# A change to a kernel

A Trainium2 kernel in raw Bass. Each change is traced through the code before it is run; then its result is given, and at the end why.

## The inputs

From the reference program:

~~~python
D_MODEL = 1024
BATCH = 1
SEQ = 512
DEPTH = 1
DEC_BATCH = 1
DEC_SEQ = 2048
PAST_LEN = 128
MIX_WIDTH = D_MODEL
FOURIER_WIDTH = D_MODEL // 2
N_FOURIER_GROUPS = 4
FOURIER_GROUP = FOURIER_WIDTH // N_FOURIER_GROUPS
HEAD_DIM = 64
N_HEADS = (MIX_WIDTH - FOURIER_WIDTH) // HEAD_DIM
N_KV_HEADS = 2
Q_PER_KV = N_HEADS // N_KV_HEADS
ATTN_WIDTH = N_HEADS * HEAD_DIM
KV_WIDTH = N_KV_HEADS * HEAD_DIM
IN_WIDTH = FOURIER_WIDTH + ATTN_WIDTH + 2 * KV_WIDTH
WINDOW = 128
BLOCK = 128
D_FF = 4 * D_MODEL
LN_EPS = 1e-5
DEEPNORM_ALPHA = (2.0 * DEPTH) ** 0.25
DEEPNORM_BETA = (8.0 * DEPTH) ** -0.25
NEG_BIG = -1e30
kernel_name = 'hymba_fnet_swa_alibi_deepnorm_encoder'
_drawn_inputs = setup_inputs
def setup_inputs(seed: int = 0) -> dict:
    key = jax.random.key(seed)
    ks = jax.random.split(key, 16)
    f32 = jnp.float32
    nrm = lambda k, shape, s: jax.random.normal(k, shape, f32) * s
    return {
        'x_prompt': nrm(ks[0], (BATCH, SEQ, D_MODEL), 1.0),
        'x_sample': nrm(ks[1], (DEC_BATCH, DEC_SEQ, D_MODEL), 1.0),
        'ln_emb_g': 1.0 + nrm(ks[2], (D_MODEL,), 0.02),
        'ln_emb_b': nrm(ks[3], (D_MODEL,), 0.02),
        'w_in': nrm(ks[4], (DEPTH, D_MODEL, IN_WIDTH), D_MODEL ** -0.5),
        'w_fourier': nrm(ks[5], (DEPTH, N_FOURIER_GROUPS, FOURIER_GROUP, FOURIER_GROUP), FOURIER_GROUP ** -0.5),
        'sink_logits': nrm(ks[6], (DEPTH, N_HEADS), 0.5),
        'w_out': nrm(ks[7], (DEPTH, MIX_WIDTH, D_MODEL), DEEPNORM_BETA * MIX_WIDTH ** -0.5),
        'ln_mix_g': 1.0 + nrm(ks[8], (DEPTH, D_MODEL), 0.02),
        'ln_mix_b': nrm(ks[9], (DEPTH, D_MODEL), 0.02),
        'w_ff1': nrm(ks[10], (DEPTH, D_MODEL, D_FF), D_MODEL ** -0.5),
        'w_ff2': nrm(ks[11], (DEPTH, D_FF, D_MODEL), DEEPNORM_BETA * D_FF ** -0.5),
        'ln_ffn_g': 1.0 + nrm(ks[12], (DEPTH, D_MODEL), 0.02),
        'ln_ffn_b': nrm(ks[13], (DEPTH, D_MODEL), 0.02),
    }
def setup_inputs(seed=0):
    import zlib
    import numpy as np
    out = dict(_drawn_inputs(seed))
    spreads = {}
    factors = {'ln_emb_b': 2.796,
     'sink_logits': 8.0,
     'ln_mix_g': 7.653,
     'ln_mix_b': 7.287,
     'ln_ffn_g': 8.284,
     'ln_ffn_b': 7.924}
    for name, (base, spread) in spreads.items():
        noise = np.random.default_rng([zlib.crc32(name.encode()), seed]).standard_normal(out[name].shape)
        drawn = base * np.exp(spread * noise) if base else spread * noise
        out[name] = __import__('jax').numpy.asarray(drawn.astype(out[name].dtype))
    for name, factor in factors.items():
        out[name] = (out[name] * factor).astype(out[name].dtype)
    return out
~~~

## The kernel

This version passes the check below. Parts that the changes do not touch are left out, as marked.

~~~python
import itertools
import math
from contextlib import ExitStack
import numpy as np
import concourse.bass as bass
from concourse import mybir
F32 = mybir.dt.float32
F32R = mybir.dt.float32r
ACT = mybir.ActivationFunctionType
ALU = mybir.AluOpType
P = 128
D = 1024
KT = D // P
SEQS = ((0, 512), (512, 2048))
TOK = sum(s for _, s in SEQS)
GRP = 512
NG = TOK // GRP
TPG = GRP // P
NT = TOK // P
FOUR = 512
NFG = 4
HD = 64
NH = 8
NKV = 2
QPK = NH // NKV
IN_W = FOUR + NH * HD + 2 * NKV * HD
KROW = FOUR + NH * HD
VROW = KROW + NKV * HD
UNITS = IN_W // P
FF = 4 * D
EPS = 1e-5
ALPHA = 2.0 ** 0.25
QSCALE = -1.0 / math.sqrt(HD)
BIG = 1e30
UP_GROUPS = ((0, 512), (1024, 384), (1792, 384))
UP_ORDER = (("P1", "A11", "B11"), ("P6", "S2", "T2"), ("P2", "A12", "B21"), ("P5", "S1", "T1"), ("P7", "S3", "T3"),
            ("P4", "A22", "T4"), ("P3", "S4", "B22"))
DOWN_ORDER = (("P1", "A11", "B11"), ("P6", "S2", "T2"), ("P2", "A12", "B21"), ("P7", "S3", "T3"), ("P5", "S1", "T1"),
              ("P4", "A22", "T4"), ("P3", "S4", "B22"))
H_ORDER = ("A11", "A12", "A22", "S1", "S2", "S3", "S4")
T_ORDER = ("T1", "T3", "T4", "T2")
X_SLOT = {b: j for j, (_, _, b) in enumerate(UP_ORDER)}
def first_pair(g):
    return sum(half // P for _, half in UP_GROUPS[:g])
def pair_of(q):
    g = max(g for g in range(len(UP_GROUPS)) if first_pair(g) <= q)
    return g, q - first_pair(g)
def split_mm(tensor, out, w_hi, w_lo, m_hi, m_lo, first, last, again=False):
# ... lines 49 to 54 stand in the diff
        if not last:
            ctx.callback(self.release)
    def release(self):
        if self.used:
            self.nc.clear_and_free_semaphores(self.used)
            self.nc.all_engine_barrier()
    def sb(self, name, shape, dt=F32):
        return self.ctx.enter_context(self.nc.sbuf_tensor(f"{self.phase}_{name}", shape, dt))
    def ps(self, name, shape):
        return self.ctx.enter_context(self.nc.psum_tensor(f"{self.phase}_{name}", shape, F32))
    def sem(self, name):
        self.used.append(self.nc.alloc_semaphore(f"{self.phase}_{name}"))
        return self.used[-1]
    def sems(self, name, n):
        return [self.sem(f"{name}{i}") for i in range(n)]
def embed_project(nc, x, ln_g, ln_b, w_in, ident, ident_d, xn_d, proj_d, w2_d, t_d, load_mixing, load_first_unit):
    FC = 3 * P
    REST = IN_W - FC
    with ExitStack() as ctx:
        al = Phase(nc, ctx, "a")
        gain = al.sb("gain", [P, D])
        shift = al.sb("shift", [P, D])
        w_raw = al.sb("w_raw", [P, 4 * IN_W])
        w_hi = al.sb("w_hi", [P, KT, IN_W], F32R)
        w_lo = al.sb("w_lo", [P, KT, IN_W], F32R)
        x_in = al.sb("x_in", [P, TPG, D])
        x_nrm = al.sb("x_nrm", [P, TPG, D])
        xg = al.sb("xg", [P, 2, D])
        stats = al.sb("stats", [P, TPG, 2, 6])
        mv = al.sb("mv", [P, TPG, 2])
        var_eps = al.sb("var_eps", [P, TPG])
        rstd = al.sb("rstd", [P, TPG])
        mhalf = al.sb("mhalf", [P, TPG])
        eps = al.sb("eps", [P, TPG])
        xt_hi = al.sb("xt_hi", [P, KT, GRP], F32R)
        xt_lo = al.sb("xt_lo", [P, KT, GRP], F32R)
        stage = al.sb("stage", [P, 4, GRP])
        bank = al.ps("bank", [P, 8, 512])
        const_in, mhalf_set = al.sem("const_in"), al.sem("mhalf_set")
        w_first = [w_raw[:, k * FC:(k + 1) * FC] for k in range(KT)]
        w_rest = [w_raw[:, at:at + REST] for at in (KT * FC, KT * FC + REST, 0, REST, 2 * REST)]
        WR = len(w_rest)
        w_first_ld, w_rest_ld = al.sems("w_first_ld", KT), al.sems("w_rest_ld", WR)
        w_hi_done, w_split = al.sem("w_hi_done"), al.sem("w_split")
        x_ld, x_free = al.sems("x_ld", TPG), al.sem("x_free")
# ... lines 100 to 106 left out
        quad = w_raw[:, 0:2 * 4 * 512].rearrange("p (s b c) -> p s b c", s=2, b=4)
# ... lines 108 to 112 left out
        def _(sp):
            for k in range(KT):
                sp.dma_start(w_first[k], w_in[k * P:(k + 1) * P, 0:FC]).then_inc(w_first_ld[k], 16)
                if k == 4:
                    sp.dma_start(gain[:], ln_g.partition_broadcast(P)).then_inc(const_in, 16)
                    sp.dma_start(shift[:], ln_b.partition_broadcast(P)).then_inc(const_in, 16)
                    sp.dma_start(ident[:], ident_d).then_inc(const_in, 16)
# ... lines 120 to 195 left out
        def _(dve):
# ... lines 197 to 237 left out
            def xt_lows(g):
                for k in range(KT):
                    dve.wait_ge(xt_hi_done, g * KT + k + 1)
                    dve.tensor_tensor(xt_lo[:, k, :], bank[:, k, :], xt_hi[:, k, :].bitcast(F32),
# ... lines 242 to 263 left out
        def _(act):
# ... lines 265 to 277 left out
            def body(g, first):
# ... lines 279 to 281 left out
                for k in range(KT):
                    act.wait_ge(turned, g * KT + KT + k + 1)
                    act.copy(xt_hi[:, k, :], bank[:, k, :]).then_inc(xt_hi_done, 1)
# ... lines 285 to 287 left out
                for m in range(UNITS):
# ... lines 289 to 291 left out
                    act.mul(stage[:, m % 4, :], bank[:, m % 8, :], QSCALE if is_q else 1.0
# ... lines 293 to 297 left out
        def _(pe):
            pe.sem_inc(turned, KT)
            pe.wait_ge(const_in, 48)
            def body(g, first):
                if first:
                    for j in range(TPG):
                        pe.wait_ge(xn_ready, j + 1)
                        for k in range(KT):
                            mm = pe.transpose(bank[:, k, j * P:(j + 1) * P], x_nrm[:, j, k * P:(k + 1) * P],
                                              ident[:])
                            if j == TPG - 1:
                                mm.then_inc(turned, 1)
                else:
                    pe.wait_ge(xn_ready, g * TPG + TPG)
                    for k in range(KT):
                        pe.wait_ge(stage_done, g * UNITS + (k + 9 if k < UNITS - 8 else k + 1))
                        for j in range(TPG):
                            mm = pe.transpose(bank[:, k, j * P:(j + 1) * P], x_nrm[:, j, k * P:(k + 1) * P],
                                              ident[:])
                        mm.then_inc(turned, 1)
                for m in range(UNITS):
                    out = bank[:, m % 8, :]
# ... lines 320 to 333 left out
def fourier(nc, proj_d, mixing, u_first_ld, vt_raw, k_raw, q_raw, table_ds, heads_d, load_keys_values, load_queries):
# ... lines 335 to 340 left out
    with ExitStack() as ctx:
# ... lines 342 to 345 left out
        t_raw = [*(k_raw[:].rearrange("p v t -> p (v t)")[:, s * WIDE:(s + 1) * WIDE] for s in range(2)), vt_raw]
# ... lines 347 to 364 left out
        bank = al.ps("bank", [P, 8, 512])
# ... lines 366 to 433 left out
        def _(dve):
# ... lines 435 to 475 left out
            def table_low(i):
                hi, lo, raw = table(i)
                dve.wait_ge(t_hi_done, i + 1)
                dve.tensor_tensor(lo, raw, hi.bitcast(F32), ALU.subtract).then_inc(t_split, 1)
# ... lines 480 to 482 left out
            def z_low_of(n, j):
                z = 4 * n + j
                dve.wait_ge(z_hi_done, z + 1)
                dve.tensor_tensor(z_lo[:, j, :], bank[:, z % 3, :], z_hi[:, j, :].bitcast(F32),
                                  ALU.subtract).then_inc(z_split, 1)
            def combine(n, odd):
# ... lines 489 to 496 left out
                for i in range(len(groups)):
                    end0, o, sin = bias[:, n, i, odd:odd + 1], i * size, sine[:, odd, i, :]
                    if odd:
                        cos = bank[:, 6, i * q:i * q + q]
# ... lines 501 to 504 left out
                    for b, at, c, w in () if odd else even_chunks(job, i):
                        end = min(c + w, q + 1)
                        dve.scalar_tensor_tensor(out[:, slot, o + 2 * c:o + 2 * end - 1:2],
                                                 bank[:, b, at:at + end - c], end0, sin[:, c:end], ALU.add,
# ... lines 509 to 511 left out
                        last = dve.scalar_tensor_tensor(out[:, slot, top:top - 2 * (end - a) + 1:-2],
                                                        bank[:, b, at + a - c:at + end - c], end0, sin[:, a:end],
# ... lines 514 to 518 left out
            for i in range(2):
                dve.wait_ge(ab_hi_done, i + 1)
                dve.tensor_tensor(ab_lo[:, i, :], bank[:, 6 + i, :], ab_hi[:, i, :].bitcast(F32), ALU.subtract
# ... lines 522 to 549 left out
        def _(act):
# ... lines 551 to 558 left out
            def table_high(n):
                hi, lo, raw = table(n)
                act.wait_ge(t_ld[n % 3], 16 * (n // 3 + 1))
                act.copy(hi, raw).then_inc(t_hi_done, 1)
            def z_high(n, odd):
                for j in (2, 3) if odd else (0, 1):
                    z = 4 * n + j
                    act.wait_ge(z_done, z + 1)
                    act.copy(z_hi[:, j, :], bank[:, z % 3, :]).then_inc(z_hi_done, 1)
            def copy_bias(n):
                count = len(units[n][1])
                act.wait_ge(ends_mixed, n + 1)
                act.mul(bias[:, n, 0:count, :].rearrange("p g e -> p (g e)"), bank[:, 7, 0:2 * count],
                        1.0 / math.sqrt(SEQS[units[n][0]][1])).then_inc(bias_done, 1)
            def copy_sine(n, odd):
# ... lines 574 to 578 left out
                act.copy(sines(n)[:, odd, :, 0:q], bank[:, 7 if odd else 5, 0:len(groups) * q].rearrange(
                    "p (g t) -> p g t", t=q)).then_inc(sine_done, 1)
            for i in range(2):
                act.wait_ge(ab_done, i + 1)
                act.copy(ab_hi[:, i, :], bank[:, 6 + i, :]).then_inc(ab_hi_done, 1)
# ... lines 584 to 606 left out
        def _(pe):
            def mix_ends(n):
# ... lines 609 to 613 left out
                for i, g in enumerate(groups):
                    cols = slice(g * P, (g + 1) * P)
                    mm = split_mm(pe, bank[:, 7, 2 * i:2 * i + 2], ab_hi[:, 0, cols], ab_lo[:, 0, cols],
                                  ends_hi[:, n, i, :], ends_lo[:, n, i, :], True, True)
                mm.then_inc(ends_mixed, 1)
            def channels(n, odd):
# ... lines 620 to 623 left out
                for kind in (2, 3) if odd else (0, 1):
# ... lines 625 to 627 left out
                    for i in range(4):
# ... lines 629 to 631 left out
                        mm = split_mm(pe, bank[:, z % 3, s0], f_hi[:, n % 2, kind, s0], f_lo[:, n % 2, kind, s0],
                                      ab_hi[:, part, cols], ab_lo[:, part, cols], True, True)
                    mm.then_inc(z_done, 1)
            def positions(n, odd):
# ... lines 636 to 643 left out
                for j in range(len(groups)):
# ... lines 645 to 651 left out
                    for i, (b, at, kind, c, w) in order:
# ... lines 653 to 656 left out
                        mm = split_mm(pe, bank[:, b, at:at + w], z_hi[:, kind, d0:d0 + P], z_lo[:, kind, d0:d0 + P],
# ... lines 658 to 660 left out
            for i in range(2):
                pe.matmul(bank[:, 6 + i, :], chan[:, i, :], wf.rearrange("p g d -> p (g d)"), start=True, stop=True
# ... lines 663 to 674 left out
def attend(nc, bias_d, ident, operands, load_queries, heads_d, load_w_out, load_first_heads):
    AHEAD = {"scores": 6, "bias": 5, "exp": 4, "turn": 3, "high": 2, "rest": 1, "values": 0}
# ... lines 677 to 679 left out
    with ExitStack() as ctx:
        al = Phase(nc, ctx, "c")
        k_raw, vt_raw, q_raw, snk, k_ld, v_ld, q_ld, snk_in = operands
# ... lines 683 to 699 left out
        tr = al.ps("tr", [P, 4, P])
# ... lines 701 to 842 left out
        def _(act):
# ... lines 844 to 863 left out
            def outputs(b, s):
                act.wait_ge(tr_done, b + 1)
                wait(act, ot_st[s], (b - s) * 8)
                act.copy(ot[:, s, :, :], tr[:]).then_inc(ot_done, 1)
# ... lines 868 to 870 left out
                        work(*now)
            def before(b, s, h, nxt):
                later = not (isinstance(b, int) and b == 0)
                if h == 4:
                    sinks(b, s)
                if h == 6 and later:
                    outputs(b - 1, 1 - s)
            steps(act, step, before)
            outputs(NB - 1, (NB - 1) % 2)
        @block.tensor
        def _(pe):
            def scores(b, s, h, kbs):
                w = len(kbs) * P
                wait(pe, biased, b * NH + h - 1)
                if h == 0:
                    pe.wait_ge(q_split, b + 1)
                out, keys = sc[:, h % 2, 0:w], bass.ds((b + (kbs[0] - 1)) * P, w)
                pe.matmul(out, qs[:, s, h, :], kb[:, h // QPK, keys], start=True, stop=False)
                pe.matmul(out, qs[:, s, h, :], ka[:, h // QPK, keys], start=False, stop=True
                          ).then_inc(sc_done, 1)
            def turn(b, s, h, kbs):
                wait(pe, p_t_done, b * NH + (h - PT_BACK[h] + 1))
                pe.wait_ge(exp_done, b * NH + h + 1)
                for i in range(len(kbs)):
                    mm = pe.transpose(pt[:, PT_BANK[h], i * P:(i + 1) * P], prob[:, h % 4, i * P:(i + 1) * P],
                                      ident[:])
                mm.then_inc(pt_done, 1)
            def values(b, s, h, kbs):
                if h == 0:
                    wait(pe, o_nrm_done, b - 1)
                pe.wait_ge(p_t_done, b * NH + h + 1)
                for i, kb_ in enumerate(kbs):
                    mm = pe.matmul(pv[:, s, h, :], p_t[:, h % 4, i * P:(i + 1) * P],
                                   v_rows[:, bass.ds(b + (kb_ - 1), 1), h // QPK, :], start=i == 0,
                                   stop=i == len(kbs) - 1)
                mm.then_inc(pv_done, 1)
            def outputs(b, s):
                wait(pe, ot_done, b)
                pe.wait_ge(o_nrm_done, b + 1)
                flat = o_nrm[:, s, :, :].rearrange("p h d -> p (h d)")
                for i in range(4):
                    mm = pe.transpose(tr[:, i, :], flat[:, i * P:(i + 1) * P], ident[:])
                mm.then_inc(tr_done, 1)
            pe.wait_ge(v_ld, 16)
            for i in range(NG):
                for j in range(TPG):
# ... lines 917 to 922 stand in the diff
                for stage, work in (("scores", scores), ("turn", turn), ("values", values)):
                    if (now := at(stage, b, s, h, kbs, nxt)):
                        work(*now)
            def before(b, s, h, nxt):
                if h == 5 and not (isinstance(b, int) and b == 0):
                    outputs(b - 1, 1 - s)
            steps(pe, step, before)
            outputs(NB - 1, (NB - 1) % 2)
def shape_constants():
    out = {"ident": np.eye(P, dtype=np.float32)}
    turn = 2 * np.pi * (np.outer(np.arange(P), np.arange(P)) % P) / P
    out["chan"] = np.stack([np.cos(turn), np.sin(turn)], axis=1).astype(np.float64) / math.sqrt(P)
    for i, (_, n) in enumerate(SEQS):
        q = n // 4
        s = np.arange(1, q + 1)[:, None]
        even, odd = 2 * np.arange(q + 2)[None, :], 2 * np.arange(q)[None, :] + 1
        half_row = np.where(s == q, 0.5, 1.0) / math.sqrt(n)
        def arg(t):
            return 2 * np.pi * (s * t % n) / n
        out[f"table{i}"] = np.concatenate([np.cos(arg(even)) * (even <= n // 2), np.sin(arg(odd)), np.cos(arg(odd)),
                                           np.sin(arg(even[:, :q]))], 1) * half_row
    rel = np.arange(3 * P)[None, :] - P - np.arange(P)[:, None]
    slope = 2.0 ** (-8.0 * (np.arange(NH) + 1) / NH)
    dist = np.abs(rel)
    out["bias"] = np.where(dist[:, None, :] <= P, slope[None, :, None] * dist[:, None, :], BIG)
    return {k: v.astype(np.float32) for k, v in out.items()}
def mix_rows(n):
    g, q, half = pair_of(n // 2)[0], pair_of(n // 2)[1], n % 2
    tok0 = UP_GROUPS[g][0] + half * UP_GROUPS[g][1] + q * P
    return slice(tok0, tok0 + P)
def mix_out(nc, xn_d, heads_d, ln_g, ln_b, ident, place, place2, w_ld, x1_d, xb_d, first_tiles, load_x_first,
            load_w_first):
    with ExitStack() as ctx:
        al = Phase(nc, ctx, "d")
        gain, shift, b12 = place2[:, 0:D], place2[:, D:2 * D], place2[:, 2 * D:2 * D + 4 * P]
        yg = place2[:, 2 * D + 4 * P:4 * D + 4 * P].rearrange("p (s c) -> p s c", s=2)
        eps = al.sb("eps", [P, 1])
        mhalf = al.sb("mhalf", [P, 1])
        w_hi = al.sb("w_hi", [P, KT, D], F32R)
        w_lo = al.sb("w_lo", [P, KT, D], F32R)
        h_raw, xn, h_ld, xn_ld = first_tiles
        h_hi = al.sb("h_hi", [P, 2, KT, P], F32R)
        h_lo = al.sb("h_lo", [P, 2, KT, P], F32R)
        y = al.sb("y", [P, 2, D])
        x1 = al.sb("x1", [P, 2, D])
        mixed = place[:, 0:2 * 7 * 4 * P].rearrange("p (s j c) -> p s j c", s=2, j=7)
# ... lines 969 to 973 left out
        turn = al.ps("turn", [P, 2, 2, 512])
# ... lines 975 to 983 left out
        w_raw = [place[:, k * D:(k + 1) * D] for k in range(KT)]
# ... lines 985 to 1032 left out
        def _(act):
# ... lines 1034 to 1038 left out
            def take_quarters(n):
                q, s = n // 2, n % 2
                act.wait_ge(turned, n + 1)
                if s == 0:
                    if q >= 2:
                        act.wait_ge(mixed_st[q % 2], 16 * (q // 2))
                    act.copy(mixed[:, q % 2, X_SLOT["B11"], :], turn[:, s, 0, :])
                    act.copy(mixed[:, q % 2, X_SLOT["B21"], :], turn[:, s, 1, :]).then_inc(quarters_done, 1)
                else:
                    if q:
                        act.wait_ge(mixed_done, q)
                    act.copy(b12, turn[:, s, 0, :])
                    act.copy(mixed[:, q % 2, X_SLOT["B22"], :], turn[:, s, 1, :]).then_inc(quarters_done, 1)
            split_heads(0)
            for k in range(KT):
                act.wait_ge(w_ld[k], 16)
                act.copy(w_hi[:, k, :], w_raw[k]).then_inc(w_hi_done, 1)
# ... lines 1056 to 1063 left out
        def _(dve):
# ... lines 1065 to 1096 left out
                m = mixed[:, q % 2, :, :]
                dve.wait_ge(quarters_done, 2 * q + 2)
                dve.tensor_tensor(m[:, X_SLOT["T1"], :], b12, m[:, X_SLOT["B11"], :], ALU.subtract)
                dve.tensor_tensor(m[:, X_SLOT["T3"], :], m[:, X_SLOT["B22"], :], b12, ALU.subtract)
                dve.drain()
                dve.tensor_tensor(m[:, X_SLOT["T2"], :], m[:, X_SLOT["B22"], :], m[:, X_SLOT["T1"], :], ALU.subtract)
                dve.drain()
                dve.tensor_tensor(m[:, X_SLOT["T4"], :], m[:, X_SLOT["B21"], :], m[:, X_SLOT["T2"], :], ALU.subtract
                                  ).then_inc(mixed_done, 1)
            rest_of_heads(0)
            for k in range(KT):
                dve.wait_ge(w_hi_done, k + 1)
                dve.tensor_tensor(w_lo[:, k, :], w_raw[k], w_hi[:, k, :].bitcast(F32),
                                  ALU.subtract).then_inc(w_split, 1)
            rest_of_heads(1)
            for n in range(NT):
                norm(n)
                if n + 2 < NT:
                    rest_of_heads(n + 2)
                if n % 2 == 0 and n >= 4:
                    mix_quarters(n // 2 - 2)
            mix_quarters(NT // 2 - 2)
            mix_quarters(NT // 2 - 1)
        @block.tensor
        def _(pe):
            def product(n):
                s = n % 2
                for h in range(2):
                    cols = slice(h * 512, (h + 1) * 512)
                    for k in range(KT):
                        if h == 0 and k == 0:
                            pe.wait_ge(h_split, n + 1)
                            if n >= 2:
                                pe.wait_ge(y_done, n - 1)
                        if n == 0 and h == 0:
                            pe.wait_ge(w_split, k + 1)
                        mm = split_mm(pe, mix[:, s, h, :], h_hi[:, s, k, :], h_lo[:, s, k, :],
                                      w_hi[:, k, cols], w_lo[:, k, cols], k == 0, k == KT - 1)
                mm.then_inc(mix_done, 1)
            def transpose(n):
                s = n % 2
                pe.wait_ge(x1_done, n + 1)
                if n >= 2:
                    pe.wait_ge(quarters_done, n - 1)
                for k in range(KT):
# ... lines 1142 to 1147 stand in the diff
                product(n)
                transpose(n - 2)
            transpose(NT - 2)
            transpose(NT - 1)
def mlp_up(nc, xb_d, w1_d, ws_d, h_d, first, h_st, h_sum_st, load_down):
    NP = FF // (2 * P)
    NPROD = len(UP_ORDER)
    W_SLOT = {"A11": (0, 0), "A12": (0, 1), "S1": (0, 2), "S2": (0, 3), "A22": (1, 0), "S3": (1, 1), "S4": (1, 2)}
    BANK = {"P1": 0, "P2": 0, "P6": 1, "P7": 1, "P5": 2, "P3": 2, "P4": 3}
    with ExitStack() as ctx:
        al = Phase(nc, ctx, "u")
        x_hi = al.sb("x_hi", [P, NPROD, 4, 4, P], F32R)
        x_first, w_raw, x_first_ld, w_ld, (p1, u3, c22, h, h_sum) = first
        NFIRST = len(x_first_ld)
        x_rest = al.sb("x_rest", [P, NPROD - NFIRST, 4 * 512])
        x_lo = [(x_first[j] if j < NFIRST else x_rest[:, j - NFIRST, :]).rearrange(
            "p (q k c) -> p q k c", q=4, k=4) for j in range(NPROD)]
        w_sum = al.sb("w_sum", [P, 4, 512])
        wa_hi = al.sb("wa_hi", [P, 2, 4, 512], F32R)
        wa_lo = al.sb("wa_lo", [P, 2, 4, 512], F32R)
        wb_hi = al.sb("wb_hi", [P, 3, 512], F32R)
        wb_lo = al.sb("wb_lo", [P, 3, 512], F32R)
        u2 = al.sb("u2", [P, 512])
        bank = al.ps("bank", [P, 2, 4, 512])
        x_ld = [*x_first_ld, *al.sems("x_ld", NPROD - NFIRST)]
        x_hi_done, x_split = al.sem("x_hi_done"), al.sem("x_split")
        w_summed = al.sem("w_summed")
        w_sum_st, w_sum_ld = al.sem("w_sum_st"), al.sem("w_sum_ld")
        wa_hi_done, wa_first, wa_split = al.sem("wa_hi_done"), al.sem("wa_first"), al.sem("wa_split")
        wb_hi_done, wb_split = al.sem("wb_hi_done"), al.sem("wb_split")
        prod_done, p1_done = al.sem("prod_done"), al.sem("p1_done")
        u2_done, u3_done = al.sem("u2_done"), al.sem("u3_done")
        c_done = {c: al.sem(f"c{c}_done") for c in (12, 21, 22)}
        c_read = {c: al.sem(f"c{c}_read") for c in (11, 12, 21, 22)}
        h_done = {c: al.sem(f"h{c}_done") for c in (11, 12, 21, 22)}
        h_summed = al.sem("h_summed")
        passed = al.sem("passed")
        block = ctx.enter_context(nc.Block())
        LAST = len(UP_GROUPS) - 1
        def pairs(eng, body):
            for g in range(len(UP_GROUPS)):
                body(g, 0, 0, True, False)
                body(g, 1, 1, False, False)
                with eng.Fori(1, NP // 2 - 1) as i:
                    for s in range(2):
# ... lines 1193 to 1199 left out
        def _(sp):
            def load_w(n, slot, p):
                sp.dma_start(w_raw[slot], w1_d[bass.ds(p * P, P), :].rearrange("p (b c) -> p b c", b=4)
                             ).then_inc(w_ld[slot], 16)
# ... lines 1204 to 1263 left out
        def _(dve):
            def x_low(g, j):
                lo = x_slot(x_lo, g, j)
                dve.wait_ge(x_hi_done, g * NPROD + j + 1)
                dve.tensor_tensor(lo.bitcast(F32R), lo, x_slot(x_hi, g, j).bitcast(F32), ALU.subtract
                                  ).then_inc(x_split, 1)
            def w_sums(n, s, first=False):
                raw = w_raw[s]
# ... lines 1272 to 1274 left out
                dve.wait_ge(w_ld[s], (n - s) * 8 + 16)
                dve.tensor_tensor(w_sum[:, 0, :], raw[:, 3, :], raw[:, 2, :], ALU.add)
                dve.tensor_tensor(w_sum[:, 2, :], raw[:, 0, :], raw[:, 3, :], ALU.subtract)
                dve.drain()
                dve.tensor_tensor(w_sum[:, 1, :], w_sum[:, 0, :], raw[:, 0, :], ALU.subtract)
                dve.drain()
                dve.tensor_tensor(w_sum[:, 3, :], raw[:, 1, :], w_sum[:, 1, :], ALU.subtract).then_inc(w_summed, 1)
            def wa_low_raw(n, s):
                dve.wait_ge(wa_hi_done, 2 * n + 1)
                return dve.tensor_tensor(wa_lo[:, s, 0:2, :], w_raw[s][:, 0:2, :], wa_hi[:, s, 0:2, :].bitcast(F32),
                                         ALU.subtract)
            def wa_low_sum(n, s):
                dve.wait_ge(wa_hi_done, 2 * n + 2)
                dve.tensor_tensor(wa_lo[:, s, 2:4, :], w_sum[:, 0:2, :], wa_hi[:, s, 2:4, :].bitcast(F32),
                                  ALU.subtract).then_inc(wa_split, 1)
            def wb_low(n, s):
                dve.wait_ge(wb_hi_done, n + 1)
                dve.tensor_tensor(wb_lo[:, 1:3, :], w_sum[:, 2:4, :], wb_hi[:, 1:3, :].bitcast(F32), ALU.subtract)
                dve.tensor_tensor(wb_lo[:, 0, :], w_raw[s][:, 2, :], wb_hi[:, 0, :].bitcast(F32), ALU.subtract
# ... lines 1294 to 1305 left out
            def body(g, p, s, start, end):
                n, w = g * NP + p, UP_GROUPS[g][1]
                more = not (end and g == LAST)
                turn = end and more
# ... lines 1310 to 1316 left out
                dve.tensor_tensor(u2[:, 0:w], bank[:, s, BANK["P6"], 0:w], p1[:, 0:w], ALU.add).then_inc(u2_done, 1)
# ... lines 1318 to 1328 left out
                dve.tensor_tensor(u3[:, 0:w], bank[:, s, BANK["P7"], 0:w], p1[:, 0:w], ALU.add).then_inc(u3_done, 1)
                dve.drain()
                dve.wait_ge(c_read[22], n + 1)
                dve.tensor_tensor(c22[:, 0:w], bank[:, s, BANK["P5"], 0:w], u3[:, 0:w], ALU.add
                                  ).then_inc(c_done[22], 1)
# ... lines 1334 to 1337 left out
                if turn:
# ... lines 1339 to 1341 left out
                dve.tensor_tensor(u3[:, 0:w], bank[:, s, BANK["P4"], 0:w], u3[:, 0:w], ALU.add
                                  ).then_inc(c_done[21], 1)
                if turn:
                    x_low(g + 1, 1)
                dve.wait_ge(prod_done, n * NPROD + 7)
                dve.tensor_tensor(u2[:, 0:w], bank[:, s, BANK["P3"], 0:w], u2[:, 0:w], ALU.add
                                  ).then_inc(c_done[12], 1)
            dve.sem_inc(u3_done, 2)
            dve.sem_inc(c_done[12], 2)
            dve.sem_inc(c_done[21], 2)
# ... lines 1352 to 1358 left out
        def _(act):
            def x_high(g, j):
                act.wait_ge(x_ld[j], 16 * (g + 1))
                act.copy(x_slot(x_hi, g, j), x_slot(x_lo, g, j)).then_inc(x_hi_done, 1)
            def wa_high_raw(n, s):
                act.wait_ge(w_ld[s], (n - s) * 8 + 16)
                act.copy(wa_hi[:, s, 0:2, :], w_raw[s][:, 0:2, :]).then_inc(wa_hi_done, 1)
            def wa_high_sum(g, n, s):
# ... lines 1367 to 1370 left out
                act.copy(wa_hi[:, s, 2:4, :], w_sum[:, 0:2, :]).then_inc(wa_hi_done, 1)
# ... lines 1372 to 1374 left out
            def wb_high(n, s):
                act.copy(wb_hi[:, 1:3, :], w_sum[:, 2:4, :])
                act.copy(wb_hi[:, 0, :], w_raw[s][:, 2, :]).then_inc(wb_hi_done, 1)
# ... lines 1378 to 1386 left out
            def finish(n, c, src, w):
                act.wait_ge(c_done[c], n + (1 if c == 22 else 3))
                relu(n, c, src, w)
                square(n, c, w)
            def body(g, p, s, start, end):
                n, w = g * NP + p, UP_GROUPS[g][1]
                more = not (end and g == LAST)
                turn = end and more
                act.wait_ge(prod_done, n * NPROD + 1)
                act.wait_ge(u3_done, n + 2)
                act.copy(p1[:, 0:w], bank[:, s, BANK["P1"], 0:w]).then_inc(p1_done, 1)
# ... lines 1398 to 1403 left out
                    wa_high(g, n + 1, 1 - s)
                act.wait_ge(prod_done, n * NPROD + 3)
                relu(n, 11, bank[:, s, BANK["P2"], 0:w], w)
                if more and not start:
                    wa_high(g + 1 if end else g, n + 1, 1 - s)
                square(n, 11, w)
                if turn:
                    x_high(g + 1, 0)
                    x_high(g + 1, 1)
                finish(n, 22, c22[:, 0:w], w)
                if turn:
                    x_high(g + 1, 2)
                    x_high(g + 1, 3)
                finish(n, 21, u3[:, 0:w], w)
                if more:
                    act.wait_ge(prod_done, n * NPROD + NPROD)
                    wb_high(n + 1, 1 - s)
                if not turn:
                    finish(n, 12, u2[:, 0:w], w)
            for c in c_read:
                act.sem_inc(c_read[c], 1)
                if c != 12:
                    act.sem_inc(h_st[c], 16)
            act.sem_inc(h_summed, 1)
            act.sem_inc(h_sum_st, 16)
            wa_high_raw(0, 0)
            x_high(0, 0)
            x_high(0, 1)
            wa_high_sum(0, 0, 0)
            x_high(0, 2)
            wb_high(0, 0)
            x_high(0, 3)
            pairs(act, body)
        @block.tensor
        def _(pe):
            def body(g, p, s, start, end):
                n, w = g * NP + p, UP_GROUPS[g][1]
                for j, (prod, a, b) in enumerate(UP_ORDER):
                    if prod == "P1":
                        if start and g == 0:
                            pe.wait_ge(wa_first, 1)
                        else:
                            pe.wait_ge(wa_split, n + 1)
                        pe.wait_ge(c_read[11], n + 1)
                    elif prod == "P6":
                        if start and g == 0:
# ... lines 1450 to 1455 stand in the diff
                    elif prod == "P7":
                        pe.wait_ge(u2_done, n + 1)
                        pe.wait_ge(wb_split, n + 1)
                    elif prod == "P4":
                        pe.wait_ge(c_done[21], n + 1)
                    else:
                        pe.wait_ge(c_done[22], n + 1)
                    pe.wait_ge(x_split, g * NPROD + j + 1)
                    first = prod in ("P1", "P6", "P5", "P4")
                    out = bank[:, s, BANK[prod], 0:w].rearrange("p (q c) -> p q c", c=P)
                    side, i = W_SLOT[a]
                    for k in range(4):
                        cols = slice(k * P, (k + 1) * P)
                        hi, lo = (wb_hi[:, i, cols], wb_lo[:, i, cols]) if side else (wa_hi[:, s, i, cols],
                                                                                     wa_lo[:, s, i, cols])
# ... lines 1471 to 1477 stand in the diff
    size, col = UP_GROUPS[g][1], first_pair(g) * P
    _, a, b = DOWN_ORDER[j]
    sp.dma_start(slot[:, 512 - size:512], h_d[H_ORDER.index(a), k * P:(k + 1) * P, col:col + size]).then_inc(loaded, 16)
    src, at = (w2_d, raw[b]) if b in raw else (t_d, T_ORDER.index(b))
    sp.dma_start(slot[:, 512:1024], src[k * P:(k + 1) * P, at * 512:at * 512 + 512]).then_inc(loaded, 16)
def mlp_down(nc, x1_d, h_d, w2_d, t_d, ln_g, ln_b, out_d, raw_first, op_ld, last_pair):
    NK = FF // (2 * P)
    NPROD = len(DOWN_ORDER)
    NQ = max(half for _, half in UP_GROUPS) // P
    R = 8
    LAST = len(UP_GROUPS) - 1
    steps = [(g, j, k) for g in range(len(UP_GROUPS)) for j in range(NPROD) for k in range(NK)]
    SET = {"P1": 0, "P6": 1, "P2": 0, "P7": 1, "P5": 0, "P4": 1, "P3": 0}
    def tiles(g):
        return UP_GROUPS[g][1] // P
    ln_order = [(g, half, t) for g in range(len(UP_GROUPS)) for half in (1, 0) for t in range(tiles(g))]
    with ExitStack() as ctx:
        al = Phase(nc, ctx, "e", last=True)
        gain = al.sb("gain", [P, D])
        shift = al.sb("shift", [P, D])
        eps = al.sb("eps", [P, 1])
        mhalf = al.sb("mhalf", [P, 1])
        raw_rest = al.sb("raw", [P, R - len(raw_first), 1024])
        raw = [*raw_first, *(raw_rest[:, s, :] for s in range(R - len(raw_first)))]
        hi = al.sb("hi", [P, R, 1024], F32R)
        lo = al.sb("lo", [P, R, 1024], F32R)
        acc = al.sb("acc", [P, 2, NQ, D])
        p1 = al.sb("p1", [P, NQ, 512])
        u2 = al.sb("u2", [P, NQ, 512])
        u3 = al.sb("u3", [P, NQ, 512])
        stats = al.sb("stats", [P, 2 * NQ, 2, 6])
        mv = al.sb("mv", [P, 2 * NQ, 2])
        var_eps = al.sb("var_eps", [P, 2 * NQ])
        rstd = al.sb("rstd", [P, 2 * NQ])
        bank = al.ps("bank", [P, 2, 4, 512])
        const_in, const_set = al.sem("const_in"), al.sem("const_set")
        h, h_sum, h_st, h_sum_st = last_pair
        h_summed = al.sem("h_summed")
        hi_done, split, step_done = al.sem("hi_done"), al.sem("split"), al.sem("step_done")
        read = {name: al.sem(f"{name}_read") for name in ("P1", "P6", "P2", "P7", "P5", "P4", "P3")}
        tile_done = al.sem("tile_done")
        x1_ld = {half: al.sems(f"x1_ld{half}", NQ) for half in range(2)}
        stats_done, var_done, rstd_done = al.sem("stats_done"), al.sem("var_done"), al.sem("rstd_done")
        y_done = al.sem("y_done")
        y_st = {half: al.sems(f"y_st{half}", NQ) for half in range(2)}
        block = ctx.enter_context(nc.Block())
        def part(tile, n):
            return (raw[n % R] if tile is raw else tile[:, n % R, :])[:, 512 - UP_GROUPS[steps[n][0]][1]:1024]
# ... lines 1526 to 1529 left out
        def _(sp):
            def load(n):
                if n >= R:
                    sp.wait_ge(split, n - R + 1)
                load_step(sp, steps[n], raw[n % R], op_ld[n % R], h_d, w2_d, t_d)
# ... lines 1535 to 1590 left out
        def _(act):
            def high(n):
                if n >= R:
                    act.wait_ge(step_done, n - R + 1)
                act.wait_ge(op_ld[n % R], 32 * (n // R + 1))
                act.copy(part(hi, n), part(raw, n)).then_inc(hi_done, 1)
            def copy_p1(g, t):
                act.wait_ge(step_done, steps.index((g, 0, NK - 1)) + 1)
                act.wait_ge(read["P7"], first_pair(g))
                act.copy(p1[:, t, :], bank[:, g % 2, t, :]).then_inc(read["P1"], 1)
# ... lines 1601 to 1605 left out
        def _(dve):
# ... lines 1607 to 1616 left out
            def low(n):
                dve.wait_ge(hi_done, n + 1)
                dve.tensor_tensor(part(lo, n), part(raw, n), part(hi, n).bitcast(F32), ALU.subtract
                                  ).then_inc(split, 1)
            def evict(g, j, t):
                prod = DOWN_ORDER[j][0]
                src = bank[:, (SET[prod] + g) % 2, t, :]
# ... lines 1624 to 1634 left out
                else:
                    half, h = {"P5": (1, 1), "P4": (1, 0), "P3": (0, 1)}[prod]
                    dst = acc[:, half, t, h * 512:(h + 1) * 512]
                    op = dve.tensor_tensor(dst, dst, src, ALU.subtract if prod == "P4" else ALU.add)
                op.then_inc(read[prod], 1)
            def residual(g, j, t):
                prod = DOWN_ORDER[j][0]
                half, h, src = {"P5": (1, 1, u3), "P4": (1, 0, u3), "P3": (0, 1, u2)}[prod]
# ... lines 1643 to 1658 left out
            def normalise(g, half, t):
                c = half * NQ + t
                dve.drain()
                dve.wait_ge(rstd_done, ln_order.index((g, half, t)) + 1)
                dve.scalar_tensor_tensor(acc[:, half, t, :], acc[:, half, t, :], rstd[:, c:c + 1], shift[:],
                                         ALU.mult, ALU.add).then_inc(y_done, 1)
            for n, (g, j, k) in enumerate(steps):
                low(n)
                if n == R:
                    last_sums()
                    dve.wait_ge(const_in, 32)
                if g and j < 2 and k < 2 * tiles(g - 1):
                    (normalise if k % 2 else moments)(g - 1, 1 - j, k // 2)
                t = k - (R - 1)
                if j != 1 and n >= NK and 0 <= t < tiles(g if j else g - 1):
                    evict(g if j else g - 1, j - 1 if j else NPROD - 1, t)
                t = k - (R - 1) - NQ
                if j in (3, 4, 5) and 0 <= t < tiles(g):
                    residual(g, {3: 6, 4: 4, 5: 5}[j], t)
                if g == LAST and j == NPROD - 1 and 0 <= k - 8 < 4:
                    (normalise if k % 2 else moments)(LAST, 1, (k - 8) // 2)
            for t in range(2, tiles(LAST)):
                moments(LAST, 1, t)
                for first in range(tiles(LAST)):
                    half_moments(0, first, 0)
                normalise(LAST, 1, t)
            for t in range(tiles(LAST)):
                evict(LAST, NPROD - 1, t)
                if t:
                    normalise(LAST, 0, t - 1)
                moments(LAST, 0, t, 1)
            normalise(LAST, 0, tiles(LAST) - 1)
        @block.tensor
        def _(pe):
            FREED = {"P1": ("P4", -1), "P6": ("P3", -1), "P2": ("P1", 0), "P7": ("P6", 0), "P5": ("P2", 0),
                     "P4": ("P7", 0), "P3": ("P5", 0)}
            AGAIN = ("P2", "P7", "P3")
            def product(n, t):
                g, j, k = steps[n]
                prod = DOWN_ORDER[j][0]
                s = n % R
                tok = 512 - UP_GROUPS[g][1] + t * P
                if k == 0:
                    name, back = FREED[prod]
                    if g + back >= 0:
                        pe.wait_ge(read[name], first_pair(g + back) + min(t + 1, tiles(g + back)))
# ... lines 1705 to 1710 stand in the diff
                for t in range(tiles(steps[n][0])):
                    mm = product(n, t)
                mm.then_inc(step_done, 1)
            for t in range(tiles(LAST)):
                for n in range(TAIL, len(steps)):
                    if t == 0:
                        pe.wait_ge(split, n + 1)
                    mm = product(n, t)
                mm.then_inc(tile_done, 1)
def build(nc, d, s, y):
    with ExitStack() as ctx:
        ident = ctx.enter_context(nc.sbuf_tensor("ac_ident", [P, P], F32))
        snk = ctx.enter_context(nc.sbuf_tensor("c_snk", [P, NH], F32))
        vt_raw = ctx.enter_context(nc.sbuf_tensor("c_vt_raw", [P, TOK], F32))
        wf = vt_raw[:, 0:NFG * P].rearrange("p (g d) -> p g d", d=P)
        chan = vt_raw[:, NFG * P:(NFG + 2) * P].rearrange("p (i d) -> p i d", d=P)
        q_raw = ctx.enter_context(nc.sbuf_tensor("c_q_raw", [P, 2, NH, P], F32))
        u_first_ld = nc.alloc_semaphore("b_u_first_ld")
        in_ld, snk_in, v_ld = (nc.alloc_semaphore(name) for name in ("b_in_ld", "c_snk_in", "c_v_ld"))
        k_ld = [nc.alloc_semaphore(f"c_k_ld{g}") for g in range(NG)]
        def load_mixing(sp):
            sp.dma_start(wf, d["w_fourier"].rearrange("g c d -> c g d")).then_inc(in_ld, 16)
            sp.dma_start(chan, d["chan"]).then_inc(in_ld, 16)
            sp.dma_start(snk[:], d["sink"].partition_broadcast(P)).then_inc(snk_in, 16)
        def load_first_unit(sp):
            tok0, size = SEQS[1]
            sp.dma_start(q_raw[:].rearrange("p s h t -> p (s h t)"), s["proj"][0:P, tok0:tok0 + size]
                         ).then_inc(u_first_ld, 16)
        embed_project(nc, d["x"], d["ln_emb_g"], d["ln_emb_b"], d["w_in"], ident, d["ident"], s["x_norm"], s["proj"],
                      d["w_ff2"], s["t"], load_mixing, load_first_unit)
        k_raw = ctx.enter_context(nc.sbuf_tensor("c_k_raw", [P, NKV, TOK], F32))
        with ExitStack() as stages:
            q_ld = [nc.alloc_semaphore(f"c_q_ld{slot}") for slot in range(2)]
            q_view = s["proj"][FOUR:KROW, :].rearrange("(h d) t -> d h t", d=HD)
            def load_keys_values(sp):
                for g in range(NG):
                    tok = slice(g * GRP, (g + 1) * GRP)
                    for half in range(2):
                        sp.dma_start(k_raw[half * HD:(half + 1) * HD, :, tok],
                                     s["proj"][KROW:KROW + P, tok].rearrange("(v d) t -> d v t", d=HD)
                                     ).then_inc(k_ld[g], 16)
                sp.dma_start(vt_raw[:], s["proj"][VROW:, :]).then_inc(v_ld, 16)
            def load_queries(pool, b, slot=None):
                slot = b if slot is None else slot
                for half in range(2):
                    pool.dma_start(q_raw[half * HD:(half + 1) * HD, slot, :, :], q_view[:, :, bass.ds(b * P, P)]
                                   ).then_inc(q_ld[slot], 16)
            fourier(nc, s["proj"], (chan, wf, in_ld), u_first_ld, vt_raw, k_raw, q_raw, [d["table0"], d["table1"]], s["heads"],
# ... lines 1759 to 1762 left out
            w_raw = [tile.rearrange("p (b c) -> p b c", b=4) for tile in (
                vt_raw[:, 0:4 * 512], q_raw[:].rearrange("p s h t -> p (s h t)"))]
            small = (vt_raw[:, 4 * 512:5 * 512], keys[:, 8 * 512:9 * 512], keys[:, 9 * 512:10 * 512],
# ... lines 1766 to 1768 left out
            w_ld = [nc.alloc_semaphore(f"u_w_ld{slot}") for slot in range(2)]
            w_out_ld = [nc.alloc_semaphore(f"d_w_ld{k}") for k in range(KT)]
            def load_w_first(sp):
                for p in range(2):
                    sp.dma_start(w_raw[p], d["w_ff1"][p * P:(p + 1) * P, :].rearrange("p (b c) -> p b c", b=4)
                                 ).then_inc(w_ld[p], 16)
# ... lines 1775 to 1778 left out
            with ExitStack() as mixing:
                place = mixing.enter_context(nc.sbuf_tensor("d_place", [P, KT * D], F32))
# ... lines 1781 to 1793 left out
                attend(nc, d["bias"], ident, (k_raw, vt_raw, q_raw, snk, k_ld, v_ld, q_ld, snk_in), load_queries,
                       s["heads"], load_w_out, load_first_heads)
                mix_out(nc, s["x_norm"], s["heads"], d["ln_mix_g"], d["ln_mix_b"], ident, place, keys, w_out_ld,
# ... lines 1797 to 1799 left out
            op_ld = [nc.alloc_semaphore(f"e_op_ld{slot}") for slot in range(8)]
            raw_first = [tile.rearrange("p b c -> p (b c)")[:, half * D:(half + 1) * D] for tile in w_raw for half in range(2)]
            def load_down(sp, slot):
                for n in (2 * slot, 2 * slot + 1):
                    load_step(sp, (0, 0, n), raw_first[n], op_ld[n], s["h"], d["w_ff2"], s["t"])
            mlp_up(nc, s["xb"], d["w_ff1"], s["ws"], s["h"], (x_first, w_raw, x_ld, w_ld, small), h_st, h_sum_st,
                   load_down)
        mlp_down(nc, s["x1"], s["h"], d["w_ff2"], s["t"], d["ln_ffn_g"], d["ln_ffn_b"], y, raw_first, op_ld,
# ... lines 1808 to 1834 left out
~~~

## The check

Each version is built for the chip and then run in the instruction-level simulator with its race detector on. The run must end, and the outputs must be finite and agree with the reference within bounds. A version can fail by a data race, a semaphore race, a deadlock, NaN or inf, wrong values, a read of memory that it has not written, or a refusal by the build. The simulator fills memory that was never written with NaN and refuses most reads of bytes that still belong to an earlier tile.

## Change 1, to the kernel above

~~~diff
--- before.py
+++ after.py
@@ -49,6 +49,9 @@
     tensor.matmul(out, w_lo, m_hi, start=first, stop=False, skip_group_check=again)
     tensor.matmul(out, w_hi, m_lo, start=False, stop=False, skip_group_check=again)
     return tensor.matmul(out, w_hi, m_hi, start=False, stop=last, skip_group_check=again)
+def keep_busy(tensor, out, a, b, n):
+    for _ in range(n):
+        tensor.matmul(out, a, b, start=True, stop=True)
 class Phase:
     def __init__(self, nc, ctx, phase, last=False):
         self.nc, self.ctx, self.phase, self.used = nc, ctx, phase, []
@@ -917,6 +920,7 @@
                     tok = slice((i * TPG + j) * P, (i * TPG + j + 1) * P)
                     mm = pe.transpose(v_bank(i)[:, j * P:(j + 1) * P], vt_raw[:, tok], ident[:])
                 mm.then_inc(v_turned, 1)
+            keep_busy(pe, tr[:].rearrange("p i t -> p (i t)"), ident[:], vt_raw[:, 0:512], 3)
             pe.wait_ge(k_split, NG)
             pe.wait_ge(v_done, NG)
             def step(b, s, h, kbs, nxt):
@@ -1142,6 +1146,8 @@
                     mm = pe.transpose(turn[:, s, k // 4, (k % 4) * P:(k % 4 + 1) * P],
                                       x1[:, s, k * P:(k + 1) * P], ident[:])
                 mm.then_inc(turned, 1)
+            pe.wait_ge(w_ld[0], 16)
+            keep_busy(pe, turn[:, 0, 0, :], w_raw[0][:, 0:P], w_raw[0][:, 0:512], 2)
             product(0)
             product(1)
             for n in range(2, NT):
@@ -1450,6 +1456,10 @@
                             pe.wait_ge(wa_split, 1)
                         pe.wait_ge(u3_done, n + 1)
                     elif prod == "P2":
+                        if start and g:
+                            pe.wait_ge(c_done[21], n + 1)
+                            keep_busy(pe, bank[:, s, BANK["P4"], 0:w], wa_hi[:, s, 0, 0:P],
+                                      x_hi[:, 0, 0:w // P, 0, :], 16)
                         pe.wait_ge(p1_done, n + 1)
                     elif prod == "P5":
                         pe.wait_ge(c_done[12], n + 1)
@@ -1471,7 +1481,10 @@
                         mm = split_mm(pe, out, hi, lo, x_hi[:, j, 0:w // P, k, :],
                                       x_lo[j][:, 0:w // P, k, :].bitcast(F32R), first and k == 0, k == 3, not first)
                     mm.then_inc(prod_done, 1)
+            pe.wait_ge(w_ld[1], 16)
+            keep_busy(pe, bank[:, 1, 3, :], w_raw[1][:, 0, 0:P], w_raw[1][:, 0, :], 3)
             pairs(pe, body)
+            keep_busy(pe, bank[:, 0, 0, 0:384], wa_hi[:, 0, 0, 0:P], x_hi[:, 0, 0:3, 0, :], 10)
 def load_step(sp, step, slot, loaded, h_d, w2_d, t_d):
     raw = {"B11": 0, "B21": 2, "B22": 3}
     g, j, k = step
@@ -1705,6 +1718,7 @@
                 return split_mm(pe, bank[:, (SET[prod] + g) % 2, t, :], hi[:, s, tok:tok + P], lo[:, s, tok:tok + P],
                                 hi[:, s, 512:1024], lo[:, s, 512:1024], k == 0 and prod not in AGAIN, k == NK - 1,
                                 prod in AGAIN)
+            keep_busy(pe, bank[:, 1, 3, :], h[:, 0, 0, 0:P], h[:, 0, 0, :], 2)
             TAIL = len(steps) - 6
             for n in range(TAIL):
                 pe.wait_ge(split, n + 1)
~~~

### Trace

1. Diff, in order.
 - `keep_busy` issues n matmuls, each `start=True, stop=True`, with no semaphore.
 - `attend`: three matmuls into `tr` from `ident` and `vt_raw[:, 0:512]`, before the `k_split` and `v_done` waits.
 - `mix_out`: wait `w_ld[0]` 16, then two into `turn[:, 0, 0, :]` from `w_raw[0]`.
 - `mlp_up`, P2 at `start and g`: wait `c_done[21]` n+1, then 16 into bank P4 of set s from `wa_hi[:, s, 0]` and `x_hi[:, 0]`.
 - `mlp_up` prologue: wait `w_ld[1]` 16, then three into `bank[:, 1, 3, :]`. Epilogue: ten into `bank[:, 0, 0, 0:384]`.
 - `mlp_down`: two into `bank[:, 1, 3, :]` from `h[:, 0, 0, ...]`.

2. `attend`, operands. `tr` is [128, 4, 128] fp32, 2048 bytes per partition, one bank; flattened it is [128, 512]. `ident` and the `vt_raw` slice are both fp32. `pe.wait_ge(v_ld, 16)` stands above the V transposes, and the load fills all of `vt_raw`. `ident` is already read by those transposes. So every operand byte is written and awaited.

3. Who else uses `tr` there? `outputs` transposes into it on the same queue, and ACT copies it only after `tr_done`. The Trainium skill's PSUM page says MATMULs start and complete in program order, so the junk lands before the first real transpose, which overwrites it. Could `v_bank(i)` include `tr`? Its definition is left out. `sc` at two banks, `pv` plausibly two and `tr` one leave up to three for `pt`; five V groups fit without `tr`, but the printed lines do not prove it. This stays open.

4. Could a prefetch overwrite `vt_raw` during the three matmuls? `w_raw[0]` is a view of `vt_raw[:, 0:2048]`, but `load_w_first` is handed to `mix_out`, after this phase. `load_w_out` fills `place`, as `w_raw` in `mix_out` shows. `load_first_heads` fills `first_tiles`, whose placement is left out. Head tiles serve all 20 token tiles of `mix_out`, while `load_w_first` needs `vt_raw` in that same phase, so sharing is unlikely.

5. `mix_out`. `w_raw[0]` is `place[:, 0:1024]`, fp32, [128, 128] stationary and [128, 512] moving. ACT uses the same `act.wait_ge(w_ld[k], 16)`. Later writers of `place` are the copies into `mixed`: `take_quarters(0)` first waits `turned >= 1`, which the last transpose of `transpose(0)` raises, behind `keep_busy` on the PE queue. DVE writes `mixed` only after `quarters_done`. The output bank is set 0 half 0 of `turn`; its first reader is that same ACT copy, and `transpose(0)` writes all four 128-column pieces beforehand. This hunk is ordered on both sides.

6. P2 hunk, first trip. UP_GROUPS has three entries and NP = 4096/256 = 16, so it fires at n=16 and n=32, s=0, w=384. `dve.sem_inc(c_done[21], 2)` starts the count at 2, and each body adds 1 with the instruction that reads bank P4. At n=16 the wait is 17, meaning 15 bodies, 0 to 14, have read P4. The previous owner of set 0 is n=14, so its read is over. Body 15 uses set 1. At n=32 the wait is 33: bodies 0 to 30, same result.

7. Does the earlier wait deadlock? Body 14's P4 needs no PE work beyond what is already issued, and nothing in body 14 needs body 16. The real P4 carries the same threshold later, so the wait merely moves from sixth place to third. For g=0 the branch is skipped, and `start` is true only in the `body(g, 0, 0, True, False)` call, outside the loop.

8. Operands at P2. P1 of the same n waited `wa_split >= 17` and `x_split >= g*7+1`, so `wa_hi[:, 0, 0]` and slot 0 of the new group's `x_hi` are complete. ACT's next write to slot 0 of `wa_hi` is for n=18, issued in body 17 after `prod_done` values behind these matmuls. `x_hi` slot 0 changes only at the next turn, again after `prod_done`. Both operands are F32R. `start=True` clears bits in bank 3 only, per the PSUM page's zero region, so the P1 sum that P2 continues in bank 0 is kept. The real P4 opens with start true.

9. Is the shape accepted? The output slice is [128, 384] while the moving slice is [128, 3, 128]; `body` rearranges its own output to match. Element counts agree, 384 each, within one bank. `values` pairs `pv[:, s, h, :]`, [128, 64], with `v_rows[:, bass.ds(..., 1), h // QPK, :]`, [128, 1, 64], so unequal ranks build, though only with a unit dimension. A strict builder check is a residual risk. The hardware walks both patterns by element and would be content.

10. Prologue. `w_raw[1]` is [128, 4, 512] fp32 over `q_raw`, filled by `load_w_first` with one increment of 16; `(n - s) * 8 + 16` at n=1, s=1 is also 16. Might the next load into slot 1 overwrite it while PE reads? SP's wait is left out, but a refill must follow the n=1 consumers: `wb_high(1, 1)` runs after `prod_done >= 7` and the `wa_high` for n=1 after `prod_done >= 1`, both behind these matmuls. That orders the refill and its increment. Bank [1, 3] has its next reader after P4 of n=1.

11. Epilogue. The last body is n=47, s=1. Bank [0, 0] was last used by n=46; ACT's reads are the `p1` copy and `relu(46, 11, ...)`. P1 of n=47 waited `c_read[11] >= 48`, and the initial 1 plus 47 reads covers bodies 0 to 46, taking `relu`, whose body is left out, to raise it. With `more` false at n=47, ACT rewrites neither slot 0 of `wa_hi` nor `x_hi`. Shapes are as in step 9.

12. The epilogue signals nobody; can the next phase overwrite `x_hi` under it? `release` ends the phase with `all_engine_barrier`, and such a barrier is a drain and wait across the five engines. The PSUM page says drain waits for the engine to go fully idle. That closes it.

13. `mlp_down`. `h` survives the phase because `last_sums` still uses it. ACT wrote it before the barrier. Are columns 384 to 511 written? The last groups have w=384, but group 0 has 512, so full rows were filled. Its view and dtype are left out. The printed mlp_down lines show no writer of `h`; `last_sums` is left out but is named for the sums. Bank [1, 3] is next overwritten by P6 tile 3 on the same engine, with start true at k=0, before any eviction waits are met.

14. Weighing. No fault was followed to an end. The riskiest new access is the P4 bank write at n=16, closed by `pe.wait_ge(c_done[21], n + 1)` against the preset of 2. Residual doubts are the unequal ranks of step 9 (H) and the unseen `v_bank` of step 3 (B). The forecast is a pass.

Verdict before the run: it passes the check (chance of passing: 83 in 100).

### Result

The version passed the check. It also gave the right result on a Trainium2 chip.

## Why change 1 passed

A near version failed with a data race:

~~~text
RaceCondition: Single-core race (core 0)
WRITE(c_vt_raw) without proper synchronization with prior op READ(c_vt_raw) which is PE instruction #4358, but this WRITE is only synchronized with PE instructions through #4355. The current op is SDMA packets on HWDGE queue of SP (qSPDynamicHW) engines 0,1,2,3,4,5,6,7,8,9,10,11,12,13,14,15 (#209 on engine 0).
Prior Instruction I-9328 :  PE Matmult out=[dt.float32@u_bank_set+3584:[[4096, 128], [1, 512]]] in=[dt.float32@c_vt_raw_set:[[2560, 128], [1, 512]], dt.float32@c_vt_raw_set:[[2560, 128], [1, 128]]] start_tensor_calc=True stop_tensor_calc=True tile_size=(128, 128) tile_position=(0, 0) 
[cut]
~~~

From that version to this one:

~~~diff
--- before.py
+++ after.py
@@ -1482,6 +1482,6 @@
                                       x_lo[j][:, 0:w // P, k, :].bitcast(F32R), first and k == 0, k == 3, not first)
                     mm.then_inc(prod_done, 1)
-            pe.wait_ge(w_ld[0], 16)
-            keep_busy(pe, bank[:, 1, 3, :], w_raw[0][:, 0, 0:P], w_raw[0][:, 0, :], 3)
+            pe.wait_ge(w_ld[1], 16)
+            keep_busy(pe, bank[:, 1, 3, :], w_raw[1][:, 0, 0:P], w_raw[1][:, 0, :], 3)
             pairs(pe, body)
             keep_busy(pe, bank[:, 0, 0, 0:384], wa_hi[:, 0, 0, 0:P], x_hi[:, 0, 0:3, 0, :], 10)
@@ -1719,6 +1719,5 @@
                                 hi[:, s, 512:1024], lo[:, s, 512:1024], k == 0 and prod not in AGAIN, k == NK - 1,
                                 prod in AGAIN)
-            pe.wait_ge(op_ld[0], 32)
-            keep_busy(pe, bank[:, 1, 3, :], raw[0][:, 512:512 + P], raw[0][:, 512:1024], 2)
+            keep_busy(pe, bank[:, 1, 3, :], h[:, 0, 0, 0:P], h[:, 0, 0, :], 2)
             TAIL = len(steps) - 6
             for n in range(TAIL):
~~~

The easiest place to break was the prologue of `mlp_up`: `keep_busy` increments no semaphore, so some existing wait has to hold the next DMA into its operand. The message supplies the rule: a DMA write must be synchronized with earlier PE reads of the same bytes.

The near version read `w_raw[0]`, a view of `vt_raw`. Its output, `u_bank_set+3584`, is `bank[:, 1, 3, :]`. The printed users of slot 0 for n=0, such as `wa_high_raw(0, 0)` and `wb_high(0, 0)`, run in the prologue without waiting on `prod_done`. A refill that follows them is therefore ordered behind no new matmul. The message agrees: the SP write is synchronized with PE only through #4355, while the read is #4358.

With `w_raw[1]`, `wb_high(1, 1)` runs after `act.wait_ge(prod_done, n * NPROD + NPROD)`, that is 7 at n=0. Those products stand behind `keep_busy` on PE, so a refill after slot 1's users is ordered. SP's own wait is left out.

The second hunk removes a likely fault of the same kind, not run separately. Refilling `raw[0]` needs only `sp.wait_ge(split, n - R + 1)`, 1 at n=8, which no matmul raises. `h` is not a target of that load.

The trace in hindsight. The forecast was right. Step 10 decided it: it found the `prod_done` waits, at least 1 and at least 7, between the new reads of slot 1 and its refill. Step 6 recounts correctly: 17 less the preset of 2 leaves bodies 0 to 14, and 33 leaves bodies 0 to 30.

Step 3 (`v_bank`), step 4 (`first_tiles`), step 10 (SP's wait), step 11 (`relu`) and step 13 (view and writer of `h`) rested partly on left-out lines. The pass settles for this build that the unequal ranks of step 9 are accepted and that the check finds no conflict at `tr`. The correct result on the chip is a separate observation.

To carry over. When filler matmuls without a semaphore read a DMA-refilled buffer, follow the refill's wait back through that slot's users and check that it depends on the increment of a later matmul or drain of the same PE queue; two slots of one buffer can differ in this.
